# A change to a kernel

A Trainium2 kernel in raw Bass. Each change is traced through the code before it is run; then its result is given, and at the end why.

## The inputs

From the reference program:

~~~python
D_MODEL = 2048
BATCH = 1
SEQ = 256
DEPTH = 1
CHUNK = 64
EPS = 1e-6
MIX_WIDTH = D_MODEL
SSD_HEAD_DIM = 64
SSD_INNER = MIX_WIDTH // 2
SSD_HEADS = SSD_INNER // SSD_HEAD_DIM
SSD_GROUPS = 2
SSD_STATE = 128
SSD_CONV = 4
SSD_CONV_DIM = SSD_INNER + 2 * SSD_GROUPS * SSD_STATE
FOX_HEAD_DIM = 64
FOX_INNER = MIX_WIDTH - SSD_INNER
FOX_HEADS = FOX_INNER // FOX_HEAD_DIM
Q_BLOCK = 128
PEER_HEADS = 8
PEER_N_KEYS = 128
PEER_N_EXPERTS = PEER_N_KEYS * PEER_N_KEYS
PEER_KEY_DIM = 256
PEER_TOPK = 16
PEER_TOKEN_BLOCK = 128
IN_SPLITS = (SSD_INNER, SSD_CONV_DIM, SSD_HEADS, FOX_INNER, FOX_INNER, FOX_INNER, FOX_HEADS)
IN_PROJ_DIM = sum(IN_SPLITS)
N_MEM = 256
HEAD_DIM = 128
N_ATTN_HEADS = 8
ATTN_WIDTH = N_ATTN_HEADS * HEAD_DIM
CONV_CH = D_MODEL // 2
MIX_WIDTH_2 = ATTN_WIDTH + CONV_CH
IN_WIDTH = 3 * ATTN_WIDTH + 2 * CONV_CH
CONV_K = 31
MOBA_BLOCK = 256
MOBA_TOPK = 3
Q_CHUNK = 64
N_BUCKETS = 32
MAX_DISTANCE = 2048
N_CROSS_HEADS = 4
CROSS_HEAD_DIM = 128
def setup_inputs(seed=0):
    out = dict(first_inputs(seed))
    for name, value in second_inputs(seed + 1).items():
        if name != "x":
            out[name + "_2"] = value
    return out
def setup_inputs(seed=0):
    import zlib
    import numpy as np
    out = dict(_drawn_inputs(seed))
    spreads = {}
    factors = {'g_mix_2': 5.426,
     'conv_b_2': 3.152,
     'conv_ln_g_2': 5.822,
     'conv_ln_b_2': 6.466,
     'g_cross_2': 8.0,
     'g_mem_2': 8.0,
     'g_mlp_2': 9.465,
     'g_final_2': 7.911}
    for name, (base, spread) in spreads.items():
        noise = np.random.default_rng([zlib.crc32(name.encode()), seed]).standard_normal(out[name].shape)
        drawn = base * np.exp(spread * noise) if base else spread * noise
        out[name] = __import__('jax').numpy.asarray(drawn.astype(out[name].dtype))
    for name, factor in factors.items():
        out[name] = (out[name] * factor).astype(out[name].dtype)
    return out
~~~

## The kernel

This version passes the check below. Parts that the changes do not touch are left out, as marked.

~~~python
import numpy as np
import concourse.bass as bass
from concourse import mybir
from concourse.alu_op_type import AluOpType as ALU
from contextlib import ExitStack
F32 = mybir.dt.float32
F32R = mybir.dt.float32r
U32 = mybir.dt.uint32
ACT = mybir.ActivationFunctionType
AX = mybir.AxisListType
P = 128
D = 2048
T = 256
TT = T // P
# ... lines 15 to 21 left out
FOX_HEADS = 16
# ... lines 23 to 33 left out
STREAM += [("ck", "F", 4), ("cv", "C", 4), ("vg", "F", 16), ("qk2", "F", 16), ("v2", "R", 8), ("out2", "R", 16),
# ... lines 35 to 41 left out
for _name, _kind, _n in STREAM:
    UNIT0[_name], ROUND0[_name] = _u, _g
    _u += _n
    _g += {"F": _n // 4, "R": _n // 8, "C": 1, "O": 2}[_kind]
# ... lines 46 to 56 left out
for _name, _n in [("ident", P), ("tri", P), ("ones", P), ("ntri", P), ("gt", P), ("flip", P),
# ... lines 58 to 61 left out
class Steps:
    def __init__(self, eng, sem):
        self.eng, self.sem, self.n, self.loops = eng, sem, 0, []
    def did(self, inst):
        inst.then_inc(self.sem, 1)
        self.n += 1
    def wait(self):
        self.eng.wait_ge(self.sem, lin(self.n, *((var, per) for var, per, _ in self.loops)))
    def do(self, inst):
        self.did(inst)
        self.wait()
# ... lines 73 to 86 left out
def build(nc, x_in, mem_in, stream, cols_in, consts_in, rows_in, wide_in, wdtf_in, keys_in,
          rel_in, onehot_in, out):
    ctx = ExitStack()
    with ctx:
        base = [-(-nc.sbuf_base // 32) * 32]
        def at(name, shape, dt, offset):
            return nc.alloc_sbuf_tensor_at(name, shape, dt, offset=offset)
# ... lines 94 to 100 left out
        def sem(name):
            return ctx.enter_context(nc.semaphore(name))
        raw = sb("raw", [P, RAW, UNIT])
        w_hi = [sb(f"w_hi{i}", [P, UNIT], F32R) for i in range(SPLIT)]
        w_lo = [sb(f"w_lo{i}", [P, UNIT], F32R) for i in range(SPLIT)]
        a1_at = base[0]
        a1 = [sb("a1_hi", [P, KT, T], F32R), sb("a1_lo", [P, KT, T], F32R)]
        a2_at = base[0]
        a2 = [sb("a2_hi", [P, KT, T], F32R), sb("a2_lo", [P, KT, T], F32R)]
        x = sb("x", [P, TT, D])
        work_at = base[0]
        WORK = 47104
        base[0] += WORK
        consts = sb("consts", [P, NCONST])
        cols = sb("cols", [P, NCOLS])
        rows = sb("rows", [P, 48])
        wdtf_at = base[0]
        wdtf = sb("wdtf", [P, KT, 32])
        tmp_at = base[0]
        tmp = sb("tmp", [P, 4, T])
        sp = sb("sp", [P, 6, TT, 32])
        acum = sb("acum", [P, 4, SSD_HEADS])
        stat = sb("stat", [P, 16])
        amax = sb("amax", [P, 4, TT])
        asum = sb("asum", [P, 4, TT])
        assert base[0] <= nc.sbuf_usable_end, (base[0], nc.sbuf_usable_end)
        def C(name, a=0, b=None):
            lo, hi = CONSTS[name]
# ... lines 129 to 135 stand in the diff
        dtf = at("dtf", [32, T], F32, work_at + 24576)
        xdt = at("xdt", [P, TT, SSD_INNER], F32, a2_at)
# ... lines 138 to 143 stand in the diff
        moba_p = at("moba_p", [P, 3, 384], F32, work_at + 28672)
        cross_p = at("cross_p", [P, 2, 512], F32, work_at + 16384)
        cross_t = at("cross_t", [P, 2, 512], F32, work_at + 20480)
        act0 = at("act0", [P, KT, T], F32, work_at)
        wide = at("wide", [P, D], F32, work_at + 16384)
        cand = at("cand", [P, 2, TT, 256], F32, work_at + 24576)
        onehot = at("onehot", [P, PICKS, TOPK], F32, work_at + 24576)
        pick_a = at("pick_a", [P, 8, P], F32, work_at + 24576)
        pick_b = at("pick_b", [P, 8, P], F32, work_at + 28672)
        gbuf = at("gbuf", [P, 4, TBLOCKS, 4 * TBLOCK], F32, work_at + 16384)
        pk = work_at + 32768
        top_v = [at(f"top_v{tt}", [P, 16, TOPK], F32, o) for tt, o in enumerate((pk, wdtf_at))]
        top_i = [at(f"top_i{tt}", [P, 16, TOPK], U32, o + 1024) for tt, o in enumerate((pk, wdtf_at))]
        top_f = at("top_f", [P, 16, TOPK], F32, pk + 2048)
        sc = at("sc", [P, TT, PEER_HEADS, TOPK], F32, pk + 3072)
        pos = [at(f"pos{tt}", [P, PEER_HEADS, TOPK], U32, pk + o) for tt, o in enumerate((4096, 12928))]
        posab = at("posab", [P, 2, PICKS], U32, pk + 4608)
        posf = at("posf", [P, 2, PICKS], F32, pk + 5632)
        picked = at("picked", [P, TT, 3, PICKS], F32, pk + 6656)
        pickT = at("pickT", [P, 3, T], F32, pk + 9728)
        gsum = at("gsum", [P, TT, PEER_HEADS], F32, pk + 12800)
        first = at("first", [P, PEER_HEADS], F32, pk + 12864)
        qT = at("qT", [P, 16, T], F32, a2_at)
        keys = at("keys", [P, 16, P], F32, a2_at + 16384)
        s_sb = [at("s_sb0", [P, 16, P], F32, a2_at + 24576), at("s_sb1", [P, 16, P], F32, work_at + 16384)]
        stage = at("stage", [P, 2, PEER_KEYS, TBLOCK], F32, a2_at + 16384)
        e0_act = [at("e0_hi", [P, KT, T], F32R, a2_at + 16384), at("e0_lo", [P, KT, T], F32R, work_at)]
        act1 = at("act1", [P, KT, T], F32, a2_at)
        e1_hi = at("e1_hi", [P, 14, T], F32R, pk)
        e1_tail = at("e1_tail", [P, 2, T], F32R, tmp_at)
        e1_lo = at("e1_lo", [P, KT, T], F32R, a2_at)
# ... lines 175 to 181 left out
        conv = at("conv", [P, CONV_TILES, T], F32, work_at)
        k2 = at("k2", [P, ATTN_HEADS, T], F32, work_at + 8192)
        v2 = at("v2", [P, TT, 1024], F32, work_at + 8192)
        ln_buf = at("ln_buf", [P, 2, T], F32, wdtf_at)
        mem = at("mem", [P, TT, D], F32, work_at)
        ckT = at("ckT", [P, 4, T], F32, work_at + 34816)
        cv = at("cv", [P, TT, 512], F32, work_at + 38912)
        cqT = at("cqT", [P, 4, T], F32, work_at + 24576)
        norm = at("norm", [P, TT, D], F32, work_at)
        bank = [psum(f"bank{i}") for i in range(8)]
        raw_full = [sem(f"raw_full{i}") for i in range(RAW)]
        hi_done = sem("hi_done")
        split_done = sem("split_done")
        mm_done = sem("mm_done")
        bank_free = sem("bank_free")
        dve_own = sem("dve_own")
        pool_own = sem("pool_own")
        s_x = [sem(f"s_x{tt}") for tt in range(TT)]
        s_small = sem("s_small")
        s_rel = sem("s_rel")
        sq_done = sem("sq_done")
        rs_done = sem("rs_done")
        normed = sem("normed")
        tr_done = sem("tr_done")
        tmp_full = sem("tmp_full")
        tmp_split = sem("tmp_split")
        a2_ready = sem("a2_ready")
        wd_done = sem("wd_done")
        s_sp = sem("s_sp")
        dtf_done = sem("dtf_done")
        sp_dve = sem("sp_dve")
# ... lines 213 to 218 stand in the diff
        cbm_done = sem("cbm_done")
        xs_done = sem("xs_done")
        xdt_done = sem("xdt_done")
        arow_done = sem("arow_done")
        seg_done = sem("seg_done")
        exp_done = sem("exp_done")
        m_done = sem("m_done")
        y_done = sem("y_done")
        y_out = sem("y_out")
        ysq_done = sem("ysq_done")
        ms_done = sem("ms_done")
        rv_done = sem("rv_done")
        rt_done = sem("rt_done")
        at_s = sem("at_s")
        at_max = sem("at_max")
        at_exp = sem("at_exp")
        at_p = sem("at_p")
        at_t = sem("at_t")
        at_tc = sem("at_tc")
        at_o = sem("at_o")
        at_oc = sem("at_oc")
        resid = sem("resid")
        s_wide = sem("s_wide")
        s_keys = sem("s_keys")
# ... lines 243 to 287 left out
        def e1_tile(half, k):
            if half:
                return e1_lo[:, k, :]
            return e1_hi[:, k, :] if k < 14 else e1_tail[:, k - 14, :]
        HEAD0 = {"fox": 0, "moba": FOX_HEADS, "cross": FOX_HEADS + ATTN_HEADS}
# ... lines 293 to 296 left out
        FOX = dict(CAUSAL, name="fox", heads=FOX_HEADS, d=64, masked=True, p=fox_p, slots=4, t=fox_t, t_slots=2,
# ... lines 298 to 302 left out
        OUT0 = {"fox": 0, "moba": FOX_HEADS // 2, "cross": FOX_HEADS // 2 + ATTN_HEADS}
# ... lines 304 to 324 left out
            for tt in range(TT):
                eng.dma_start(x[:, tt, :], x_in[tt * P:(tt + 1) * P, :]).then_inc(s_x[tt], 16)
            for j in range(RAW):
                eng.dma_start(raw[:, j, :], stream[j, :, :]).then_inc(raw_full[j], 16)
            with eng.Fori(1, UNITS // RAW) as g:
                for j in range(RAW):
                    eng.wait_ge(split_done, g * RAW + (j - RAW + 1))
                    eng.dma_start(raw[:, j, :], stream[bass.ds(g * RAW + j, 1), :, :].rearrange("a p n -> p (a n)"))\
                        .then_inc(raw_full[j], 16)
            for tt in range(TT):
                eng.wait_ge(fin, tt + 1)
                eng.dma_start(out[tt * P:(tt + 1) * P, :], x[:, tt, :]).then_inc(s_out, 16)
            eng.wait_ge(s_out, 32)
        @block.gpsimd
        def _(pool):
            eng = nc.gpsimd
            own = Steps(eng, pool_own)
            eng.dma_start(consts[:, :], consts_in).then_inc(s_small, 16)
            eng.dma_start(cols[:, :], cols_in).then_inc(s_small, 16)
            eng.dma_start(rows[:, :], rows_in.partition_broadcast(P)).then_inc(s_small, 16)
            eng.dma_start(wdtf[:, :, :], wdtf_in).then_inc(s_small, 16)
            own.do(eng.memset(stat[:, 12:14], -0.5))
            def rsqrt(name):
                eng.wait_ge(sq_done, TT * (NQ[name] + 1))
# ... lines 349 to 354 stand in the diff
            def load_gates(r, g):
                src = gates_d[:, :, bass.ds(lin(0, (r, 16 * TBLOCK), (g, 4 * TBLOCK)), 4 * TBLOCK)]
                eng.dma_start(gbuf[:, bass.ds(g, 1), :, :].rearrange("p a b n -> p (a b) n"),
                              src.rearrange("b p n -> p b n")).then_inc(g_full, 16)
            for i in range(2):
                eng.wait_ge(g_write[i], 16 * (TBLOCKS // 2))
            with eng.Fori(2, 4) as g:
                load_gates(None, g)
                eng.wait_ge(g_full, lin(-16, (g, 16)))
            with eng.Fori(1, PEER_ROUNDS) as r:
                with eng.Fori(0, 4) as g:
                    eng.wait_ge(g_used, lin(4 - 16, (r, 16), (g, 4)))
                    load_gates(r, g)
                    eng.wait_ge(g_full, lin(-16, (r, 64), (g, 16)))
            eng.dma_start(mem[:, :, :], mem_in.rearrange("(t p) d -> p t d", p=P)).then_inc(s_mem, 16)
            eng.wait_ge(g_used, 16 * PEER_ROUNDS)
            eng.dma_start(wide[:, :], wide_in[0:1, :].partition_broadcast(P)).then_inc(s_wide, 16)
            rsqrt("gmem")
            rsqrt("lnf")
            rsqrt("gmix")
            eng.wait_ge(mm_done, UNIT0["vg"] + 1)
            eng.dma_start(rel_sb[:, :], rel_in).then_inc(s_rel, 16)
            eng.dma_start(oneh_sb[:, :], onehot_in).then_inc(s_rel, 16)
            eng.wait_ge(relT_done, 1)
# ... lines 379 to 388 left out
        def _(act):
            eng = nc.scalar
            def hi(landed, k):
                eng.wait_ge(raw_full[k % RAW], landed)
                eng.activation(w_hi[k % SPLIT][:, :], raw[:, k % RAW, :], ACT.Copy).then_inc(hi_done, 1)
# ... lines 394 to 431 left out
            def scaled_tile(name, kt):
                eng.wait_ge(tr_done, TRQ[name] + kt + 1)
                eng.activation(BUILT[name][0][:, kt, :], bank[4 + kt % 4][:, 0:T], ACT.Copy, scale=col(name, kt))\
# ... lines 435 to 446 left out
            def head_copy(a, i):
# ... lines 448 to 451 left out
                eng.activation(a["t"][:, i % a["t_slots"], 0:a["width"]], bank[6][:, 0:a["width"]], ACT.Copy).then_inc(at_tc, 1)
            junk_early = at("junk_early", [P, D], F32, work_at + 36864)
            junk_late = at("junk_late", [P, D], F32, a2_at)
# ... lines 455 to 457 left out
            eng.sem_inc(bank_free, 4)
            for j in range(SPLIT):
                hi(16, j)
            eng.wait_ge(s_small, 64)
            eng.activation(wd[0][:, :, :], wdtf[:, :, :], ACT.Copy).then_inc(wd_done, 1)
            scaled_tiles("ln1")
            eng.wait_ge(s_sp, 1)
            eng.activation(dtf[:, :], bank[6][0:32, 0:T], ACT.Copy).then_inc(dtf_done, 1)
            eng.wait_ge(sp_dve, 1)
            eng.activation(sp[:, 1, :, :], sp[:, 2, :, :], ACT.Exp).then_inc(sp_act, 1)
            eng.activation(rows[:, 32:48], rows[:, 32:48], ACT.Exp).then_inc(sp_act, 1)
            eng.wait_ge(sp_dve, 2)
            eng.activation(sp[:, 3, :, :], sp[:, 2, :, :], ACT.Ln).then_inc(sp_act, 1)
            feature("xbc", 12, 0, lambda g, j: eng.activation(
                inT[:, bass.ds(g * 4 + j, 1), :].rearrange("p a t -> p (a t)"), bank[j][:, 0:T], ACT.Copy)
                .then_inc(bank_free, 1))
            def mix_unit(s):
                u = UNIT0["v1"] + s
                eng.wait_ge(mm_done, u + 1)
                if s < 8:
                    if s % 4 == 3:
                        for tt in range(TT):
                            eng.activation(v1[:, tt, (s // 4) * 512:(s // 4) * 512 + 512], bank[2 * (s // 4) + tt][:, :],
                                           ACT.Copy).then_inc(bank_free, 1)
# ... lines 482 to 489 stand in the diff
                    for n in (2 * s - 2, 2 * s - 1):
                        i = MIX_ORDER[n]
                        eng.wait_ge(conv_done, n + 1)
                        eng.activation(inT[:, i, :], tmp[:, n % 4, :], ACT.Silu, bias=col("cb1", i)).then_inc(xbc_done, 1)
                n = s - SSD_AT - 1
                if 0 <= n < SSD_HEADS // 2:
                    for h in (2 * n, 2 * n + 1):
                        eng.wait_ge(seg_done, h + 1)
                        eng.activation(seg[:, h % 2, :], seg[:, h % 2, :], ACT.Exp).then_inc(exp_done, 1)
                i = s - 14
                if 0 <= i < Z_TILES:
                    eng.wait_ge(y_out, i + 1)
                    if i >= 4:
                        eng.wait_ge(ms_done, i - 3)
                    eng.activation(tmp[:, i % 4, :], inT[:, i, :], ACT.Square).then_inc(ysq_done, 1)
                if s == 24:
                    for g in range(2):
                        eng.wait_ge(rv_done, g + 1)
                        eng.activation(rms[:, g, :], rms[:, g, :], ACT.Sqrt).then_inc(rt_done, 1)
                if 0 <= s - FOX_AT - 1 < FOX_HEADS:
                    head_exp(FOX, s - FOX_AT - 1)
                if 0 <= s - FOX_AT - 2 < FOX_HEADS:
                    head_copy(FOX, s - FOX_AT - 2)
                mix_unit(s)
# ... lines 514 to 521 left out
            for s in range(WQ_STEPS):
                if s in KEYS_AT:
                    h = KEYS_AT[s]
                    eng.wait_ge(sk_done, h + 1)
                    for tt in range(TT):
                        eng.activation(s_sb[tt][:, 2 * h:2 * h + 2, :], bank[4 + h % 4][:, tt * T:tt * T + T]
                                       .rearrange("p (a n) -> p a n", a=2), ACT.Copy).then_inc(sk_copied, 1)
                if s < 16:
                    eng.wait_ge(mm_done, UNIT0["wq"] + s + 1)
                    eng.activation(qT[:, s, :], bank[s % 4][:, 0:T], ACT.Copy).then_inc(bank_free, 1)
# ... lines 532 to 539 left out
            def evict_group(q):
                block, half = q // 4, (q // 4) % 2
                if q % 4 == 0 and block >= 2:
                    eng.wait_ge(g_write[half], 16 * (block // 2))
                eng.wait_ge(g_mm, 4 * q + 4)
                eng.activation(stage[:, half, :, 4 * (q % 4):4 * (q % 4) + 4].rearrange("p n t -> p t n"),
                               bank[4 + q % 4][:, :].rearrange("p (t n) -> p t n", t=4), ACT.Copy).then_inc(g_evict, 1)
                if q % 4 == 3:
                    eng.wait_ge(g_evict, q + 1)
                    eng.dma_start(gates_d[block, :, :], stage[:, half, :, :].rearrange("p n t -> p (n t)"))\
                        .then_inc(g_write[half], 16)
                    eng.activation(gbuf[:, 0:2, block:block + 1, :].rearrange("p g b n -> p (g b) n"),
                                   stage[:, half, 0:8, :].rearrange("p (g n) t -> p g (n t)", g=2), ACT.Copy)\
# ... lines 553 to 585 left out
            for j in range(8):
# ... lines 587 to 593 left out
                if j < 4:
                    eng.activation(ckT[:, j, :], bank[j][:, 0:T], ACT.Copy).then_inc(bank_free, 1)
                ahead(UNIT0["ck"] + j)
            for tt in range(TT):
                eng.activation(cv[:, tt, :], bank[tt][:, :], ACT.Copy).then_inc(bank_free, 1 + 2 * tt)
            def mix2_unit(s):
# ... lines 600 to 602 left out
                if s < 16 and s % 2 == 0:
                    eng.activation(val[:, i, :], bank[s % 4][:, 0:T], ACT.Copy).then_inc(bank_free, 1)
# ... lines 605 to 608 left out
                elif s < 32 and s % 2 == 0:
                    eng.activation(q2[:, i, :], bank[s % 4][:, 0:T], ACT.Copy, scale=128 ** -0.5).then_inc(bank_free, 1)
                elif s < 32:
                    eng.activation(k2[:, i, :], bank[s % 4][:, 0:T], ACT.Copy).then_inc(bank_free, 1)
                elif s in (35, 39):
                    c = (s - 32) // 4
                    if c == 0:
                        eng.wait_ge(at_s, HEAD0["moba"] + ATTN_HEADS)
                    for tt in range(TT):
                        eng.activation(v2[:, tt, c * 512:c * 512 + 512], bank[2 * c + tt][:, :], ACT.Copy)\
                            .then_inc(bank_free, 1)
                ahead(u)
            for s in range(MIX2_STEPS):
                if s == 5:
                    eng.wait_ge(s_relT, 1)
                    eng.activation(relT[:, 0:REL], bank[5][0:ATTN_HEADS, 0:REL], ACT.Copy).then_inc(relT_done, 1)
# ... lines 625 to 636 left out
                for n in (3, 4):
                    for i in range(4 * (n - 3), 4 * (n - 3) + 4) if s == LN_AT + n else ():
                        eng.wait_ge(cn_done, i + 1)
                        eng.activation(conv[:, i, :], conv[:, i, :], ACT.Silu, scale=col("lg2", i), bias=col("lb2", i))\
                            .then_inc(cn_silu, 1)
                for n in (4, 5):
                    for i in range(4 * (n - 4), 4 * (n - 4) + 4) if s == LN_AT + n else ():
                        eng.wait_ge(cn_silu, i + 1)
                        eng.activation(a1[0][:, ATTN_HEADS + i, :], conv[:, i, :], ACT.Copy).then_inc(cn_hi, 1)
# ... lines 646 to 652 left out
            for s in range(CROSS_STEPS):
# ... lines 654 to 657 left out
                if s < CROSS_HEADS:
                    eng.wait_ge(mm_done, UNIT0["cq"] + s + 1)
                    eng.activation(cqT[:, s, :], bank[s][:, 0:T], ACT.Copy, scale=128 ** -0.5).then_inc(bank_free, 1)
# ... lines 661 to 682 left out
        def _(dve):
# ... lines 684 to 691 left out
            def split(dst, kt, src, sig, ap=None):
                h = dst[0][:, kt, :] if ap is None else dst[0][:, ap, :].rearrange("p a t -> p (a t)")
                l = dst[1][:, kt, :] if ap is None else dst[1][:, ap, :].rearrange("p a t -> p (a t)")
                own.do(eng.tensor_copy(h, src))
# ... lines 696 to 735 left out
            def resid_ready():
                own.do(eng.memset(stat[:, 8:9], 0.0))
# ... lines 738 to 749 left out
            def head_max(a, i):
                h, slot = HEAD0[a["name"]] + i, i % a["slots"]
                b = bank[a["s_banks"][i % len(a["s_banks"])]]
                eng.wait_ge(at_s, h + 1)
                if i >= a["slots"]:
                    eng.wait_ge(at_t, h - a["slots"] + 1)
                for q, (c, n) in enumerate(a["segs"]):
                    m = amax[:, i % 4, q:q + 1]
                    if a["masked"]:
                        own.did(eng.tensor_tensor_reduce(a["p"][:, slot, c:c + n], b[:, c:c + n], C("mask", 2 * P - n),
                                                         1.0, NEG, ALU.add, ALU.max, m))
                    else:
                        own.did(eng.tensor_reduce(m, b[:, c:c + n], AX.X, ALU.max))
                own.wait()
                eng.tensor_scalar(amax[:, i % 4, :], amax[:, i % 4, :], -1.0, None, ALU.mult).then_inc(at_max, 1)
            def head_norm(a, i):
                h, slot = HEAD0[a["name"]] + i, i % a["slots"]
                eng.wait_ge(at_exp, 2 * (h + 1))
                own.do(eng.reciprocal(asum[:, i % 4, :], asum[:, i % 4, :]))
# ... lines 769 to 780 left out
            eng.wait_ge(s_sp, 2)
            for tt in range(TT):
                own.did(eng.tensor_tensor(sp[:, 0, tt, :], bank[7][:, 32 * tt:32 * tt + 32], rows[:, 0:32], ALU.add))
            own.wait()
            own.do(eng.tensor_scalar(sp[:, 0, :, 16:32], sp[:, 0, :, 16:32], -1.0, None, ALU.mult))
            eng.scalar_tensor_tensor(sp[:, 2, :, :], sp[:, 0, :, :], -1.0, sp[:, 0, :, :], ALU.mult, ALU.min).then_inc(sp_dve, 1)
            eng.wait_ge(sp_act, 1)
            eng.tensor_scalar(sp[:, 2, :, :], sp[:, 1, :, :], 1.0, None, ALU.add).then_inc(sp_dve, 1)
            eng.wait_ge(sp_dve, 2)
            own.do(eng.tensor_scalar(sp[:, 4, :, :], sp[:, 2, :, :], -1.0, None, ALU.add))
            own.did(eng.tensor_scalar(sp[:, 5, :, :], sp[:, 4, :, :], 1e-30, None, ALU.max))
            own.wait()
            own.do(eng.reciprocal(sp[:, 5, :, :], sp[:, 5, :, :]))
            own.do(eng.tensor_tensor(sp[:, 5, :, :], sp[:, 5, :, :], sp[:, 1, :, :], ALU.mult))
            eng.wait_ge(sp_act, 3)
            own.do(eng.tensor_tensor(sp[:, 5, :, :], sp[:, 5, :, :], sp[:, 3, :, :], ALU.mult))
            own.do(eng.scalar_tensor_tensor(sp[:, 4, :, :], sp[:, 4, :, :], 0.0, sp[:, 1, :, :], ALU.is_equal, ALU.mult))
            own.do(eng.tensor_tensor(sp[:, 5, :, :], sp[:, 5, :, :], sp[:, 4, :, :], ALU.add))
            own.do(eng.scalar_tensor_tensor(sp[:, 0, :, :], sp[:, 0, :, :], 0.0, sp[:, 5, :, :], ALU.max, ALU.add))
            own.did(eng.tensor_scalar(sp[:, 1, :, 16:32], sp[:, 0, :, 16:32], -1.0, None, ALU.mult))
            for tt in range(TT):
                own.did(eng.scalar_tensor_tensor(sp[:, 1, tt, 0:16], sp[:, 0, tt, 0:16], -1.0, rows[:, 32:48],
                                                 ALU.mult, ALU.mult))
            own.wait()
            eng.memset(stat[:, 10:11], 0.0).then_inc(sp_dve, 1)
            feature("xbc", 12)
            def cumulative():
                eng.wait_ge(s_cum, 1)
# ... lines 809 to 814 stand in the diff
                i = MIX_ORDER[n]
                t = tmp[:, n % 4, :]
                if n >= 4:
                    eng.wait_ge(xbc_done, n - 3)
                lo_w = COLS["cw1"][0] + i * SSD_CONV
                w = [cols[:, lo_w + k:lo_w + k + 1] for k in range(SSD_CONV)]
                own.do(eng.tensor_scalar(t, inT[:, i, :], w[3], None, ALU.mult))
                for d in (1, 2, 3):
                    inst = eng.scalar_tensor_tensor(t[:, d:T], inT[:, i, 0:T - d], w[3 - d], t[:, d:T], ALU.mult, ALU.add)
                    if d < 3:
                        own.do(inst)
                    else:
                        inst.then_inc(conv_done, 1)
            def masked_cb():
                for g in range(2):
                    eng.wait_ge(cb_done, g + 1)
                    own.did(eng.tensor_tensor(cbm[:, g, 0:T], bank[4 + g][:, 0:T], C("tri", 0, T), ALU.mult))
                    own.did(eng.tensor_tensor(cbm[:, g, T:T + P], bank[4 + g][:, T:T + P], C("tri"), ALU.mult))
                own.wait()
                eng.memset(stat[:, 11:12], 0.0).then_inc(cbm_done, 1)
            def values_dt(n):
                half, tt = n // 2, n % 2
                eng.wait_ge(xs_done, n + 1)
                eng.tensor_tensor(xdt[:, tt, half * 512:half * 512 + 512].rearrange("p (h c) -> p h c", c=64),
                                  bank[6 + n % 2][:, :].rearrange("p (h c) -> p h c", c=64),
                                  sp[:, 0, tt, half * 8:half * 8 + 8].unsqueeze(2).to_broadcast([P, 8, 64]),
# ... lines 841 to 856 left out
            def gated_y(i):
                eng.wait_ge(y_done, 2 * i + 2)
                own.do(eng.scalar_tensor_tensor(inT[:, i, :], inT[:, i, :], col("dskip", i), bank[6 + i % 2][:, 0:T],
                                                ALU.mult, ALU.add))
                eng.tensor_tensor(inT[:, i, :], inT[:, i, :], inT[:, XBC_TILES + i, :], ALU.mult).then_inc(y_out, 1)
            for s in range(MIX_STEPS):
# ... lines 863 to 887 left out
                if s == 25:
                    eng.wait_ge(rt_done, 2)
                    own.do(eng.reciprocal(rms[:, :, :], rms[:, :, :]))
                if 25 <= s < 29:
                    for i in (2 * (s - 25), 2 * (s - 25) + 1):
                        own.do(eng.scalar_tensor_tensor(inT[:, i, :], inT[:, i, :], col("nw1", i), rms[:, i // 4, :],
                                                        ALU.mult, ALU.mult))
                        split(a2, i, inT[:, i, :], a2_ready)
                i = s - FOX_AT
                if 0 <= i < FOX_HEADS:
                    head_max(FOX, i)
                if 0 <= i - 1 < FOX_HEADS:
# ... lines 900 to 915 left out
            def best8(k, jobs):
                ks = slice(8 * k, 8 * k + 8)
                for src, v, i in jobs:
                    own.did(eng.max(v[:, ks], src))
                own.wait()
                for src, v, i in jobs:
                    own.did(eng.max_index(i[:, ks], v[:, ks], src))
                own.wait()
                if k == 0:
                    for src, v, i in jobs:
                        own.did(eng.match_replace(src, v[:, ks], src, NEG))
# ... lines 927 to 932 left out
            def sums(h):
                for tt in range(TT):
                    a, b = top_v[tt][:, 2 * h, :], top_v[tt][:, 2 * h + 1, :]
                    own.did(eng.tensor_tensor(cand[:, h % 2, tt, :].rearrange("p (a b) -> p a b", a=TOPK),
                                              a.unsqueeze(2).to_broadcast([P, TOPK, TOPK]),
                                              b.unsqueeze(1).to_broadcast([P, TOPK, TOPK]), ALU.add))
# ... lines 939 to 956 left out
            for tt in range(TT):
                own.did(eng.tensor_copy(top_f[:, :, :], top_i[tt][:, :, :]))
                tf = top_f[:, :, :].rearrange("p (h two) k -> p h two k", two=2)
                own.did(eng.tensor_copy(first[:, :], sc[:, tt, :, 0]))
                pf = pos[tt][:, :, :].rearrange("p h k -> p (h k)")
                own.did(eng.tensor_scalar(posab[:, 0, :], pf, 4, None, ALU.logical_shift_right))
                own.did(eng.tensor_scalar(posab[:, 1, :], pf, 15, None, ALU.bitwise_and))
                own.wait()
                eng.tensor_tensor(sc[:, tt, :, :], sc[:, tt, :, :],
                                  first[:, :].unsqueeze(2).to_broadcast([P, PEER_HEADS, TOPK]),
                                  ALU.subtract).then_inc(sm_dve, 1)
                own.do(eng.tensor_copy(posf[:, :, :], posab[:, :, :]))
                for half in range(2):
                    if waiting:
                        fill()
                    own.do(eng.tensor_tensor(onehot[:, :, :], C("iota", 0, TOPK).unsqueeze(1).to_broadcast([P, PICKS, TOPK]),
                                             posf[:, half, :].unsqueeze(2).to_broadcast([P, PICKS, TOPK]), ALU.is_equal))
                    oh = onehot[:, :, :].rearrange("p (h k) a -> p h k a", h=PEER_HEADS)
                    own.do(eng.tensor_tensor(oh, oh, tf[:, :, half, :].unsqueeze(2).to_broadcast([P, PEER_HEADS, TOPK, TOPK]),
# ... lines 976 to 978 left out
                    own.do(eng.tensor_reduce(picked[:, tt, half, :], onehot[:, :, :], AX.X, ALU.add))
            while waiting:
                fill()
            for tt in range(TT):
                eng.wait_ge(sm_act, tt + 1)
                own.do(eng.tensor_reduce(gsum[:, tt, :], sc[:, tt, :, :], AX.X, ALU.add))
                own.do(eng.reciprocal(gsum[:, tt, :], gsum[:, tt, :]))
                eng.tensor_tensor(picked[:, tt, 2, :].rearrange("p (h k) -> p h k", h=PEER_HEADS), sc[:, tt, :, :],
                                  gsum[:, tt, :].unsqueeze(2).to_broadcast([P, PEER_HEADS, TOPK]), ALU.mult)\
                    .then_inc(picks_done, 1)
            eng.wait_ge(pickT_psum, 1)
            own.did(eng.tensor_copy(pickT[:, 0:2, :].rearrange("p a t -> p (a t)"), bank[6][:, :]))
            own.did(eng.tensor_copy(pickT[:, 2, :], bank[7][:, 0:T]))
            own.wait()
            def picks(q):
# ... lines 994 to 996 left out
                eng.tensor_tensor(pick_b[:, j:j + 4, :], C("iota").unsqueeze(1).to_broadcast([P, 4, P]),
                                  pickT[:, 1, 4 * q:4 * q + 4].unsqueeze(2).to_broadcast([P, 4, P]),
                                  ALU.is_equal).then_inc(ohb_done, 1)
                for i in range(4):
                    t = 4 * q + i
                    eng.tensor_scalar(pick_a[:, j + i, :], C("iota"), pickT[:, 0, t:t + 1], pickT[:, 2, t:t + 1],
# ... lines 1003 to 1014 left out
            def gated0(g):
# ... lines 1016 to 1022 left out
                for j in range(4):
                    eng.wait_ge(g_used, 4 * g + j + 1)
                    own.did(eng.tensor_copy(e0_act[0][:, 4 * g + j, :], tile0(4 * g + j)))
# ... lines 1026 to 1029 left out
            def gated1(n):
# ... lines 1031 to 1035 left out
                for k in (n, n + 1):
                    eng.wait_ge(g_used, 16 + k + 1)
                    own.did(eng.tensor_copy(e1_tile(0, k), act1[:, k, :]))
# ... lines 1039 to 1094 left out
            def tap(i, d):
                w = COLS["cw2"][0] + (CONV_K - 1 - d) * CONV_TILES + i
                w = cols[:, w:w + 1]
                if d == 0:
                    inst = eng.tensor_scalar(conv[:, i, :], val[:, i, :], w, col("cb2", i), ALU.mult, ALU.add)
                else:
                    eng.wait_ge(dve_own, tap_done[i])
                    inst = eng.scalar_tensor_tensor(conv[:, i, d:T], val[:, i, 0:T - d], w, conv[:, i, d:T], ALU.mult, ALU.add)
                if d == CONV_K - 1:
                    inst.then_inc(cv_done, 1)
                else:
                    own.did(inst)
                    tap_done[i] = own.n
            for s in range(MIX2_STEPS):
# ... lines 1109 to 1123 left out
                if s == LN_AT:
                    eng.wait_ge(mu_done, CONV_TILES)
                    own.do(eng.tensor_scalar(ln_buf[:, 1, :], bank[5][:, 0:T], 1.0 / 1024, None, ALU.mult))
# ... lines 1127 to 1131 left out
                if s == LN_AT + 3:
                    eng.wait_ge(rt_done, 3)
                    own.do(eng.reciprocal(ln_buf[:, 0, :], ln_buf[:, 0, :]))
# ... lines 1135 to 1171 left out
            def square(r, n0):
                def extra(g, j):
                    eng.wait_ge(tmp_full, lin(n0 + j + 1, (r, RT), (g, 4)))
                    own.do(eng.tensor_tensor(tmp[:, j, :], tmp[:, j, :], tmp[:, j, :], ALU.mult))
# ... lines 1176 to 1187 left out
        def _(pe):
            eng = nc.tensor
            mm = nc.tensor.matmul
            def feature_unit(j, act_t, built=None, between=None):
                hi, lo = w_hi[j % SPLIT], w_lo[j % SPLIT]
                o = bank[j % 4][:, 0:T]
                for kt in range(KT):
                    if built and kt % 4 == 0:
                        eng.wait_ge(tmp_split, BQ[built] + kt + 4)
                    ks = slice(kt * P, kt * P + P)
                    mm(o, hi[:, ks], act_t[0][:, kt, :], start=kt == 0, stop=False)
                    mm(o, hi[:, ks], act_t[1][:, kt, :], start=False, stop=False)
                    last = mm(o, lo[:, ks], act_t[0][:, kt, :], start=False, stop=kt == KT - 1)
# ... lines 1201 to 1211 left out
            def row_unit(j, banks, act_t, k0, first, end, tile=None):
                tile = tile or (lambda half, k: act_t[half][:, k, :])
                hi, lo = w_hi[j % SPLIT], w_lo[j % SPLIT]
                for k in range(4):
                    ns = slice(k * 512, k * 512 + 512)
                    for tt in range(TT):
                        o = banks[tt][:, :]
                        ts = slice(tt * P, tt * P + P)
                        mm(o, tile(0, k0 + k)[:, ts], hi[:, ns], start=first and k == 0, stop=False)
                        mm(o, tile(0, k0 + k)[:, ts], lo[:, ns], start=False, stop=False)
                        last = mm(o, tile(1, k0 + k)[:, ts], hi[:, ns], start=False, stop=end and k == 3)
# ... lines 1223 to 1238 left out
            def turn_tile(name, src, kt):
                if kt >= 4:
                    eng.wait_ge(tmp_split, BQ[name] + kt - 3)
                for tt in range(TT):
                    last = eng.transpose(bank[4 + kt % 4][:, tt * P:tt * P + P], src[:, tt, kt * P:kt * P + P], C("ident"))
# ... lines 1244 to 1247 left out
            def head_scores(a, i, scores):
# ... lines 1249 to 1254 left out
                scores(i, bank[a["s_banks"][i % n]]).then_inc(at_s, 1)
            def head_turn(a, i):
# ... lines 1257 to 1260 left out
                for src, dst in a["turns"]:
                    last = eng.transpose(bank[6][:, dst:dst + P], a["p"][:, i % a["slots"], src:src + P], C("ident"))
                last.then_inc(at_t, 1)
            def head_out(a, i, values):
                h, d = HEAD0[a["name"]] + i, a["d"]
                k, n = i // a["heads_out"], len(a["o_banks"])
                eng.wait_ge(at_tc, h + 1)
                if i % a["heads_out"] == 0 and k >= n:
                    eng.wait_ge(at_oc, OUT0[a["name"]] + k - n + 1)
                p0 = d * (i % a["heads_out"])
                o = bank[a["o_banks"][k % n]]
                for m, (kb, src, w, dst) in enumerate(a["pv"]):
                    last = mm(o[p0:p0 + d, dst:dst + w], values(i, kb), a["t"][:, i % a["t_slots"], src:src + w],
                              start=m == 0, stop=m == len(a["pv"]) - 1)
                last.then_inc(at_o, 1)
            eng.wait_ge(s_small, 64)
            eng.wait_ge(normed, 2)
            turn("ln1", norm)
            eng.wait_ge(tmp_split, 16)
            eng.wait_ge(wd_done, 2)
            for kt in range(KT):
                for n, (w, h) in enumerate([(0, 0), (0, 1), (1, 0)]):
                    last = mm(bank[6][0:32, 0:T], wd[w][:, kt, :], a1[h][:, kt, :], start=kt == 0 and n == 0,
                              stop=kt == KT - 1 and n == 2)
            last.then_inc(s_sp, 1)
            eng.wait_ge(dtf_done, 1)
            for tt in range(TT):
                last = eng.transpose(bank[7][:, 32 * tt:32 * tt + 32], dtf[:, tt * P:tt * P + P], C("ident")[0:32, 0:32])
            last.then_inc(s_sp, 1)
            feature("xbc", 12, a1)
            def cumulative():
# ... lines 1292 to 1298 stand in the diff
                    bT, cT = inT[:, 8 + g, :], inT[:, 10 + g, :]
                    mm(bank[4 + g][:, 0:T], bT[:, 0:P], cT, start=True, stop=True)
                    mm(bank[4 + g][:, T:T + P], bT[:, P:T], cT[:, P:T], start=True, stop=True).then_inc(cb_done, 1)
            def values_turn(n):
                half, tt = n // 2, n % 2
                if n == 0:
                    eng.wait_ge(cum_dve, 1)
                eng.wait_ge(xbc_done, 8 + 4 * half)
                if n >= 2:
                    eng.wait_ge(xdt_done, n - 1)
                for i in range(4):
                    last = eng.transpose(bank[6 + n % 2][:, i * P:i * P + P], inT[:, half * 4 + i, tt * P:tt * P + P], C("ident"))
                last.then_inc(xs_done, 1)
            def arow(n):
                if n == 0:
                    eng.wait_ge(cbm_done, 1)
                if n >= 2:
                    eng.wait_ge(seg_done, 2 * n - 2)
                for h in range(2):
                    for tt in range(TT):
                        last = mm(bank[4 + n % 2][:, h * T + tt * P:h * T + tt * P + P],
                                  sp[:, 1, tt, 2 * n + h:2 * n + h + 1].to_broadcast([P, P]), C("tri"), start=True, stop=True)
                last.then_inc(arow_done, 1)
            def ssd_head(h):
                i, p0 = h // 2, 64 * (h % 2)
                if h == 0:
                    eng.wait_ge(xdt_done, 4)
                if h % 2 == 0 and i >= 2:
                    eng.wait_ge(y_out, i - 1)
                eng.wait_ge(m_done, h + 1)
                o = bank[6 + i % 2]
                mm(o[p0:p0 + 64, 0:T], xdt[:, 0, h * 64:h * 64 + 64], seg_m[:, h % 6, 0:T], start=True, stop=False)
                mm(o[p0:p0 + 64, P:T], xdt[:, 1, h * 64:h * 64 + 64], seg_m[:, h % 6, T:T + P], start=False, stop=True)\
                    .then_inc(y_done, 1)
            def mean_square(i):
                if i == 0:
                    eng.wait_ge(seg_done, SSD_HEADS)
                if i == 4:
                    eng.wait_ge(rv_done, 1)
# ... lines 1338 to 1353 stand in the diff
                if s == 4:
                    c_b()
                if s == 6:
                    values_turn(0)
                    values_turn(1)
                if s == 7:
                    values_turn(2)
                    values_turn(3)
                n = s - SSD_AT
                if 0 <= n < SSD_HEADS // 2:
                    arow(n)
                if 0 <= n - 3 < SSD_HEADS // 2:
                    ssd_head(2 * (n - 3))
                    ssd_head(2 * (n - 3) + 1)
                if 0 <= s - 16 < Z_TILES:
                    mean_square(s - 16)
                i = s - FOX_AT
                if 0 <= i < FOX_HEADS:
                    eng.wait_ge(bank_free, 4 * ROUND0["qk1"] + 4 + 2 * (i // 2) + 2)
                    head_scores(FOX, i, fox_scores)
                if 0 <= i - 2 < FOX_HEADS:
                    head_turn(FOX, i - 2)
                if 0 <= i - 3 < FOX_HEADS:
                    head_out(FOX, i - 3, lambda i, kb: v1[:, kb, i * 64:i * 64 + 64])
# ... lines 1378 to 1407 left out
            for s in range(WQ_STEPS):
                if s in KEYS_AT:
# ... lines 1410 to 1415 left out
                    for tt in range(TT):
                        for n in (2 * h, 2 * h + 1):
                            c = tt * T + (n % 2) * P
                            last = mm(bank[4 + h % 4][:, c:c + P], qT[:, n, tt * P:tt * P + P], keys[:, n, :],
# ... lines 1420 to 1426 left out
            def picks_turn():
                eng.wait_ge(picks_done, TT)
                for n in range(3):
                    for tt in range(TT):
                        o = bank[6 + n // 2][:, (n % 2) * T + tt * P:(n % 2) * T + tt * P + P]
                        last = eng.transpose(o, picked[:, tt, n, :], C("ident"))
                last.then_inc(pickT_psum, 1)
            def gate_group(q):
# ... lines 1435 to 1437 left out
                for i in range(4):
                    eng.wait_ge(oha_done, 4 * q + i + 1)
                    j = 4 * (q % 2) + i
                    mm(bank[4 + q % 4][:, i * P:i * P + P], pick_b[:, j, :], pick_a[:, j, :], start=True, stop=True)\
# ... lines 1442 to 1483 left out
            def moba_scores(i, b):
                q, k = q2[:, i, :], k2[:, i, :]
                mm(b[:, 0:P], q[:, 0:P], k[:, 0:P], start=True, stop=False)
                mm(b[:, 0:P], C("flip"), brev[:, i, P:T], start=False, stop=True)
                mm(b[:, P:3 * P], q[:, P:T], k, start=True, stop=False)
                return mm(b[:, P:3 * P], C("flip"), brev[:, i, :], start=False, stop=True)
            def mix2_side(s):
                if s == 4:
                    eng.wait_ge(s_rel, 32)
                    mm(bank[5][0:ATTN_HEADS, 0:REL], rel_sb[:, :], oneh_sb[:, :], start=True, stop=True).then_inc(s_relT, 1)
# ... lines 1494 to 1506 left out
                for i in range(CONV_TILES):
                    if s == CONV_END[i] + 1:
# ... lines 1509 to 1511 left out
                        mm(bank[5][:, 0:T], C("ones"), conv[:, i, :], start=i == 0, stop=i == CONV_TILES - 1).then_inc(mu_done, 1)
                if s == LN_AT + 2:
                    eng.wait_ge(cen_done, 1)
                    for i in range(CONV_TILES):
                        eng.wait_ge(csq_done, i + 1)
                        mm(bank[5][:, 0:T], C("ones"), val[:, i, :], start=i == 0, stop=i == CONV_TILES - 1).then_inc(var_done, 1)
            def mix2_unit(s):
# ... lines 1519 to 1527 left out
                else:
# ... lines 1529 to 1531 left out
                    if k < 2:
                        eng.wait_ge(at_oc, FOX_HEADS // 2 + 4 * (k + 1))
# ... lines 1534 to 1542 left out
            def cross_scores(i, b):
                mm(b[:, 0:T], cqT[:, i, 0:P], ckT[:, i, :], start=True, stop=True)
                return mm(b[:, T:2 * T], cqT[:, i, P:T], ckT[:, i, :], start=True, stop=True)
# ... lines 1546 to 1557 left out
            eng.wait_ge(at_oc, FOX_HEADS // 2 + ATTN_HEADS + CROSS_HEADS)
# ... lines 1559 to 1587 left out
def _constants():
    p, c = np.arange(P)[:, None], np.arange(P)[None, :]
    tri = (p <= c).astype(np.float32)
    causal = np.where(p >= c, 0.0, NEG).astype(np.float32)
    consts = np.concatenate([
        np.eye(P, dtype=np.float32), tri, np.ones((P, P), np.float32), -tri, 1 - tri,
        (p + c == P - 1).astype(np.float32), np.zeros((P, P), np.float32), causal,
        np.broadcast_to(np.arange(P, dtype=np.float32), (P, P))], axis=1)
# ... lines 1596 to 1644 left out
~~~

## The check

Each version is built for the chip and then run in the instruction-level simulator with its race detector on. The run must end, and the outputs must be finite and agree with the reference within bounds. A version can fail by a data race, a semaphore race, a deadlock, NaN or inf, wrong values, a read of memory that it has not written, or a refusal by the build. The simulator fills memory that was never written with NaN and refuses most reads of bytes that still belong to an earlier tile.

## Change 1, to the kernel above

~~~diff
--- before.py
+++ after.py
@@ -129,7 +129,8 @@
             return consts[:, lo + a:(hi if b is None else lo + b)]
         def col(name, i):
             return cols[:, COLS[name][0] + i:COLS[name][0] + i + 1]
-        inT = at("inT", [P, 36, T], F32, work_at)
+        inT = at("inT", [P, 20, T], F32, work_at)
+        qk_pad = at("qk_pad", [P, 4, 4, T], F32, work_at + 20480)
         v1 = at("v1", [P, TT, 1024], F32, work_at + 36864)
         rms = at("rms", [P, 2, T], F32, work_at + 45056)
         wd = [at("wd_hi", [P, KT, 32], F32R, work_at + 20480), at("wd_lo", [P, KT, 32], F32R, work_at + 22528)]
@@ -138,6 +139,7 @@
         cbm = at("cbm", [P, 2, 384], F32, a2_at + 16384)
         seg = at("seg", [P, 2, 384], F32, a2_at + 19456)
         seg_m = at("seg_m", [P, 6, 384], F32, a2_at + 22528)
+        cumT = at("cumT", [FOX_HEADS, T], F32, a2_at + 31744)
         fox_p = at("fox_p", [P, 4, 384], F32, work_at + 8192)
         fox_t = at("fox_t", [P, 2, 384], F32, work_at + 14336)
         moba_t = at("moba_t", [P, ATTN_HEADS, 384], F32, work_at + 16384)
@@ -213,6 +215,8 @@
         sp_act = sem("sp_act")
         s_cum = sem("s_cum")
         cum_dve = sem("cum_dve")
+        pad_done = sem("pad_done")
+        s_row = sem("s_row")
         conv_done = sem("conv_done")
         xbc_done = sem("xbc_done")
         cb_done = sem("cb_done")
@@ -349,6 +353,17 @@
                 own.do(eng.tensor_scalar(stat[:, 4:6], stat[:, 0:2], 1.0 / D, EPS, ALU.mult, ALU.add))
                 eng.tensor_tensor(stat[:, 2:4], stat[:, 4:6], stat[:, 12:14], ALU.pow).then_inc(rs_done, 1)
             rsqrt("ln1")
+            eng.wait_ge(s_sp, 2)
+            for half, p0 in ((0, 64), (1, 0)):
+                for c in (half, 2 + half):
+                    own.do(eng.memset(qk_pad[p0:p0 + 64, :, c, :], 0.0))
+                eng.memset(qk_pad[p0:p0 + 1, :, half, :], 1.0).then_inc(pad_done, 1)
+            eng.wait_ge(cum_dve, 1)
+            for h in range(FOX_HEADS):
+                t, half = h // 2, h % 2
+                if t >= 4:
+                    eng.wait_ge(at_s, 2 * (t - 4) + 2)
+                eng.dma_start(qk_pad[64 - 64 * half:65 - 64 * half, t % 4, 2 + half, :], cumT[h:h + 1, :]).then_inc(s_row, 16)
             rsqrt("ln2")
             eng.wait_ge(mm_done, UNIT0["wq"])
             eng.dma_start(keys[:, :, :], keys_in).then_inc(s_keys, 16)
@@ -482,8 +497,16 @@
                 elif s < 16:
                     eng.activation(inT[:, 4 + s, :], bank[s % 4][:, 0:T], ACT.Silu).then_inc(bank_free, 1)
                 elif s < 32:
-                    eng.activation(inT[:, 4 + s, :], bank[s % 4][:, 0:T], ACT.Copy, scale=64 ** -0.5 if s % 2 == 0 else 1.0)\
-                        .then_inc(bank_free, 1)
+                    t, c = (s - 16) // 2, 2 * (s % 2)
+                    if t == 0:
+                        eng.wait_ge(pad_done, 2)
+                    if t >= 4:
+                        eng.wait_ge(at_s, 2 * (t - 4) + 2)
+                    for half in range(2):
+                        rows64 = slice(64 * half, 64 * half + 64)
+                        inst = eng.activation(qk_pad[rows64, t % 4, c + half, :], bank[s % 4][rows64, 0:T], ACT.Copy,
+                                              scale=64 ** -0.5 if c == 0 else 1.0)
+                    inst.then_inc(bank_free, 1)
                 ahead(u)
             for s in range(MIX_STEPS):
                 if 1 <= s <= 6:
@@ -809,6 +832,7 @@
                 for tt in range(TT):
                     own.did(eng.tensor_scalar(acum[:, tt, :], bank[7][:, 16 * tt:16 * tt + 16], -1.0, None, ALU.mult))
                 own.wait()
+                own.did(eng.tensor_copy(cumT[:, :], bank[7][0:FOX_HEADS, 64:64 + T]))
                 own.do(eng.tensor_tensor(acum[:, 2, :], bank[7][:, 32:48], acum[:, 0, :], ALU.add))
                 eng.memset(stat[:, 11:12], 0.0).then_inc(cum_dve, 1)
             def convolve(n):
@@ -1292,7 +1316,9 @@
                 eng.wait_ge(sp_dve, 3)
                 for tt in range(TT):
                     mm(bank[7][:, 16 * tt:16 * tt + 16], C("tri"), sp[:, 1, tt, 0:16], start=True, stop=True)
-                mm(bank[7][:, 32:48], C("ones"), sp[:, 1, 0, 0:16], start=True, stop=True).then_inc(s_cum, 1)
+                mm(bank[7][:, 32:48], C("ones"), sp[:, 1, 0, 0:16], start=True, stop=True)
+                mm(bank[7][0:FOX_HEADS, 64:64 + P], sp[:, 1, 0, 16:32], C("gt"), start=True, stop=True)
+                mm(bank[7][0:FOX_HEADS, 64 + P:64 + T], sp[:, 1, 1, 16:32], C("ntri"), start=True, stop=True).then_inc(s_cum, 1)
             def c_b():
                 eng.wait_ge(xbc_done, 4)
                 for g in range(2):
@@ -1338,16 +1364,11 @@
                 eng.wait_ge(ysq_done, i + 1)
                 mm(bank[5][:, 0:T], C("ones"), tmp[:, i % 4, :], start=i % 4 == 0, stop=i % 4 == 3).then_inc(ms_done, 1)
             def fox_scores(i, b):
-                t, p0 = i // 2, 64 * (i % 2)
-                q, k = inT[p0:p0 + 64, 20 + 2 * t, :], inT[p0:p0 + 64, 21 + 2 * t, :]
-                f = [sp[:, 1, tt, 16 + i:17 + i] for tt in range(TT)]
-                mm(b[:, 0:P], q[:, 0:P], k[:, 0:P], start=True, stop=False)
-                mm(b[:, 0:P], C("tri"), f[0].to_broadcast([P, P]), start=False, stop=False)
-                mm(b[:, 0:P], f[0].to_broadcast([P, P]), C("ntri"), start=False, stop=True)
-                mm(b[:, P:3 * P], q[:, P:T], k, start=True, stop=False)
-                mm(b[:, P:2 * P], f[0].to_broadcast([P, P]), C("gt"), start=False, stop=False, skip_group_check=True)
-                mm(b[:, 2 * P:3 * P], f[1].to_broadcast([P, P]), C("ntri"), start=False, stop=False, skip_group_check=True)
-                return mm(b[:, P:3 * P], C("tri"), f[1].to_broadcast([P, T]), start=False, stop=True)
+                t, half = i // 2, i % 2
+                eng.wait_ge(s_row, 16 * (i + 1))
+                q, k = qk_pad[:, t % 4, half, :], qk_pad[:, t % 4, 2 + half, :]
+                mm(b[:, 0:P], q[:, 0:P], k[:, 0:P], start=True, stop=True)
+                return mm(b[:, P:3 * P], q[:, P:T], k, start=True, stop=True)
             def mix_side(s):
                 if s == 0:
                     cumulative()
~~~

### Trace

1. The hunks in order.
 - `inT` shrinks to 20 tiles. `qk_pad` [P,4,4,T] is new at work_at+20480.
 - `cumT` [16,T] is new at a2_at+31744.
 - Semaphores `pad_done` and `s_row` are new.
 - Pool gains pad memsets, 16 row DMAs on `s_row`, and waits on `s_sp`, `cum_dve` and `at_s`.
 - ACT evicts q and k in two partition halves into `qk_pad`, with waits on `pad_done` and `at_s`.
 - DVE copies bank 7 columns 64:320, rows 0:16, to `cumT`.
 - PE adds two matmuls into bank 7, and `fox_scores` becomes two matmuls behind a wait on `s_row`.

2. Space in the work area. `inT` takes 20*1024 = 20480 B. `qk_pad` takes 4*4*256*4 = 16384 B, so it ends at 36864, where `v1` starts. Tiles 12 to 19 hold z (`inT[:, 4 + s, :]`, s 8..15), so the printed uses fit 20 tiles. `wd` (20480..24576) and `dtf` (24576..25600) share the pad's bytes. Pool waits `s_sp` 2, raised by the dtf transposes, which follow the `wd` matmuls on PE; matmuls complete in program order. That closes the overlap.

3. Space for `cumT`. `seg_m` starts at 22528 and takes 6*384*4 = 9216 B, ending at 31744. `cumT` fills 31744..32768, which is `a2_lo` tile 15. The SSD split writes tiles 0..7 only. If fox pair 7 fills tile 15, its output needs head 15, whose scores wait `s_row` 256, the total of all 16 DMAs. That last value cannot be reached early, so every `cumT` read is finished before such a write.

4. Is the mathematics kept? `gt[p,n]` is 1 for p > n. The first new matmul gives row h = sum over p>n of f0, and the second gives minus the sum over p<=n of f1. The old second query tile had exactly these column terms plus a term that depends only on the query row. The old first tile had minus the prefix of f0, which differs from the new value by the total, a constant over columns. Softmax over columns cancels both constants. The values agree apart from rounding.

5. The padding. For half 0, data is in partitions 0:64 and the pad in 64:128; q row 64 is 1.0 and k row 64 receives `cumT` row h (64-0 = 64). For half 1 the pad is 0:64 and the row is 0. The memset pairs `((0, 64), (1, 0))` cover c = half and 2+half for all four slots. Each zero memset is followed by `own.do`'s wait before the 1.0 memset or a row DMA. The data rows never touch the pads, so zeros and ones survive slot reuse. The matmul's K is 128 on both operands with nothing unwritten.

6. Bank 7. Old columns are 0:48, new ones 64:320, within 512 fp32. Each matmul is a complete group with start=True; that clears bits, not data, so earlier columns stay. `sp[:,1,..,16:32]` is written before `sp_dve` 3. DVE reads after `s_cum`, now on the last matmul. The copy's `own.did` is counted by the next `own.do`, so `cum_dve` implies `cumT` is complete. `values_turn(0)` waits `cum_dve` before it reuses banks 6 and 7.

7. Slot reuse. For t = 4, ACT and Pool wait `at_s` 2, meaning heads 0 and 1 are scored; t = 7 waits for 8, heads 6 and 7. These are the last readers of the slot. Could this lock? ACT's step 24 needs head 1, which PE issues at FOX_AT+1. FOX_AT's value is left out. With FOX_AT at 22 or below, `head_exp(FOX, 1)` on ACT already needed those scores by step 24. A larger value stays unproved. Pool's queue needs rows 0..7 first, with no wait, and then the same `at_s` values, so it adds no cycle of its own.

8. The ACT eviction: two activations on rows 0:64 and 64:128, with only `inst.then_inc(bank_free, 1)` on the second. Does the count cover the first? The Trainium skill's TensorE page calls ACT's queue strict FIFO, but does not state there that an earlier activation's write has landed when a later one signals. DVE elsewhere (`masked_cb`) does `own.wait()` before a signalling memset. This place remains a lesser doubt.

9. The row DMAs. Pool runs `for h in range(FOX_HEADS)`; for t = 0..3, that is h = 0..7, no wait lies between `dma_start` calls, and each does `.then_inc(s_row, 16)`. Eight DMAs are therefore in flight on one semaphore. PE waits `s_row` 16*(i+1): head 0 waits 16, head 1 waits 32. Can 16 be reached without DMA 0 complete? The Trainium skill's DMA page, on why a semaphore rises by 16, says that two in-flight DMAs sharing one semaphore let such a wait pass on the later one's increments, and asks for one semaphore per in-flight slot. It also says that DMAs on one queue are not ordered in completion.

10. Does another line close step 9? The head's wait on `bank_free` comes from ACT, which waits `pad_done` and not a DMA. Pool never waits on `s_row` between DMAs. The middle trip h = 8 waits `at_s` 2, which proves only that heads 0 and 1 were scored, not that rows 2..7 landed. So the thresholds 16 to 240 can each be met by mixed increments; only 256 is sound. Other printed DMA waits differ: for example, `load_gates` is followed at once by a `g_full` wait, `raw_full` is per slot, and `s_small` and `s_rel` are awaited at their full totals.

11. Weighing. Values, space and operands hold. The shared `s_row` with partial thresholds is present on every schedule, as nothing orders the eight increments against PE's waits. The unordered row read (a data race) is its consequence, and the unsignalled half activation is weaker. The forecast is a semaphore race on `s_row`. A pass remains possible if the simulator treats one queue's DMAs as completing in order.

Verdict before the run: it fails with a semaphore race (chance of passing: 27 in 100).

### Result

The version failed with a semaphore race.

~~~text
SemaphoreRace: PE (I-7787) waits for semaphore $129 s_row >= 16, which can be met by Pool (I-218) (incremented it to 16) and also by Pool (I-225) (incremented it to 128): on hardware the wait may pass after either.
~~~

## Trying a fix

Step 9 found it: Pool's first row DMA (I-218) and eighth (I-225) are in flight together on `s_row`, so PE's wait for 16 is ambiguous. Pool must await each row before issuing the next. Step 8's doubt, the unsignalled first half, is given a wait too.

~~~diff
--- before.py
+++ after.py
@@ -218,4 +218,5 @@
         pad_done = sem("pad_done")
         s_row = sem("s_row")
+        half_done = sem("half_done")
         conv_done = sem("conv_done")
         xbc_done = sem("xbc_done")
@@ -365,4 +366,5 @@
                     eng.wait_ge(at_s, 2 * (t - 4) + 2)
                 eng.dma_start(qk_pad[64 - 64 * half:65 - 64 * half, t % 4, 2 + half, :], cumT[h:h + 1, :]).then_inc(s_row, 16)
+                eng.wait_ge(s_row, 16 * (h + 1))
             rsqrt("ln2")
             eng.wait_ge(mm_done, UNIT0["wq"])
@@ -507,4 +509,7 @@
                         inst = eng.activation(qk_pad[rows64, t % 4, c + half, :], bank[s % 4][rows64, 0:T], ACT.Copy,
                                               scale=64 ** -0.5 if c == 0 else 1.0)
+                        if half == 0:
+                            inst.then_inc(half_done, 1)
+                            eng.wait_ge(half_done, s - 15)
                     inst.then_inc(bank_free, 1)
                 ahead(u)
~~~

Each later row's increments now follow Pool's wait for all earlier ones, so every PE threshold names one row. The waits add no cycle, since a row DMA needs nothing from PE once issued. `half_done` reaches 1 to 16 for `s` 16 to 31, matching `s - 15`, so `bank_free` covers both halves. What remains is a deadlock through the left-out `FOX_AT`, or a data race hidden by the first message; neither looks likely. Chance of passing: 82 in 100.

The patched version passed the check.

The run confirms that the wait after each row DMA ends the race on `s_row`; the patched version was not run on a chip. It cures the fault with more order than needed. Eight rows could be in flight at once, now one, and no DMA on `s_row` follows the wait after h = 15, so that wait guards no threshold. One semaphore per slot, awaited at its full total, would keep the overlap of slots. No run tested the `half_done` hunk alone.

## Why change 1 failed

The deciding rule is the DMA page's: DMAs through one queue are not ordered in completion, and only the full count of the DMAs in flight says that data landed. Before the change the only DMA result that `fox_scores` read directly was `consts`, which PE awaited with `s_small` at 64, the total of its four printed DMAs; q and k came from `inT`, gates from `sp`.

A chip could be harmed too: PE could read a k row still holding the memset's 0.0, or for later pairs the row of head i - 8. That outcome was not run.

The trace in hindsight. The forecast was right, and steps 9 and 10 decided it. One clause of step 10 is too broad: ACT does wait for DMAs, on `raw_full` and `s_small`, but on none that raises `s_row`, so the step's conclusion holds.

Step 7 rested partly on the left-out FOX_AT, and step 3 on the unseen fox output, hence its "If". The patched version's pass settles both, and the space and values, for the check. Step 8's doubt, one increment after two activations, was patched along with the race; the chip question about the unpatched lines stays open.

To carry over. When a loop issues several DMAs with no wait between them, count how many can be in flight on one semaphore, and accept a wait only if its value is the full total of every DMA that can have raised the semaphore by then. Otherwise look for one semaphore per slot, with reuse gated on the slot's last reader, or for a wait between the DMAs, which gives up their overlap.
